# A change to a kernel

A Trainium2 kernel in Tile. Each change is traced through the code before it is run; then its result is given, and at the end why.

## The inputs

From the reference program:

~~~python
D_MODEL = 1024
BATCH = 1
SEQ = 512
DEPTH = 1
D_MIX = D_MODEL
D_LRU = D_MIX // 2
D_ATTN = D_MIX - D_LRU
LRU_BLOCKS = 8
LRU_BLOCK_W = D_LRU // LRU_BLOCKS
CONV_W = 4
LRU_C = 8.0
N_HEADS = 8
HEAD_DIM = D_ATTN // N_HEADS
MOBA_BLOCK = 256
MOBA_TOPK = 3
Q_CHUNK = 16
EPS = 1e-6
D_IN = 2 * D_LRU + 4 * D_ATTN
kernel_name = "hymba_rglru_moba_adaln_layer"
_drawn_inputs = setup_inputs
def setup_inputs(seed: int = 0) -> dict:
    key = jax.random.key(seed)
    ks = jax.random.split(key, 16)
    f32 = jnp.float32
    x = jax.random.normal(ks[0], (BATCH, SEQ, D_MODEL), f32)
    c = jax.random.normal(ks[1], (BATCH, D_MODEL), f32)
    w_ada = jax.random.normal(ks[2], (DEPTH, D_MODEL, 3 * D_MODEL), f32) * D_MODEL ** -0.5
    b_ada = jax.random.normal(ks[3], (DEPTH, 3 * D_MODEL), f32) * 0.01
    norm_g = 1.0 + 0.02 * jax.random.normal(ks[4], (DEPTH, D_MODEL), f32)
    w_in = jax.random.normal(ks[5], (DEPTH, D_MODEL, D_IN), f32) * D_MODEL ** -0.5
    conv_w = jax.random.normal(ks[6], (DEPTH, CONV_W, D_LRU), f32) * CONV_W ** -0.5
    conv_b = jax.random.normal(ks[7], (DEPTH, D_LRU), f32) * 0.01
    lru_wa = jax.random.normal(ks[8], (DEPTH, LRU_BLOCKS, LRU_BLOCK_W, LRU_BLOCK_W), f32) * LRU_BLOCK_W ** -0.5
    lru_ba = jax.random.normal(ks[9], (DEPTH, D_LRU), f32) * 0.01
    lru_wi = jax.random.normal(ks[10], (DEPTH, LRU_BLOCKS, LRU_BLOCK_W, LRU_BLOCK_W), f32) * LRU_BLOCK_W ** -0.5
    lru_bi = jax.random.normal(ks[11], (DEPTH, D_LRU), f32) * 0.01
    a0 = jax.random.uniform(ks[12], (DEPTH, D_LRU), f32, minval=0.9, maxval=0.999)
    lru_lambda = jnp.log(a0) - jnp.log1p(-a0)
    q_norm_g = 1.0 + 0.02 * jax.random.normal(ks[13], (DEPTH, HEAD_DIM), f32)
    k_norm_g = 1.0 + 0.02 * jax.random.normal(ks[14], (DEPTH, HEAD_DIM), f32)
    w_out = jax.random.normal(ks[15], (DEPTH, D_MIX, D_MODEL), f32) * D_MIX ** -0.5
    return {"x": x, "c": c, "w_ada": w_ada, "b_ada": b_ada, "norm_g": norm_g, "w_in": w_in,
            "conv_w": conv_w, "conv_b": conv_b, "lru_wa": lru_wa, "lru_ba": lru_ba,
            "lru_wi": lru_wi, "lru_bi": lru_bi, "lru_lambda": lru_lambda,
            "q_norm_g": q_norm_g, "k_norm_g": k_norm_g, "w_out": w_out}
def setup_inputs(seed=0):
    import zlib
    import numpy as np
    out = dict(_drawn_inputs(seed))
    spreads = {}
    factors = {'b_ada': 4.207,
     'norm_g': 5.327,
     'conv_b': 19.75,
     'lru_ba': 64.0,
     'lru_bi': 60.21,
     'q_norm_g': 8.0,
     'k_norm_g': 8.0}
    for name, (base, spread) in spreads.items():
        noise = np.random.default_rng([zlib.crc32(name.encode()), seed]).standard_normal(out[name].shape)
        drawn = base * np.exp(spread * noise) if base else spread * noise
        out[name] = __import__('jax').numpy.asarray(drawn.astype(out[name].dtype))
    for name, factor in factors.items():
        out[name] = (out[name] * factor).astype(out[name].dtype)
    return out
~~~

## The kernel

This version passes the check below. Parts that the changes do not touch are left out, as marked.

~~~python
from collections import deque
from contextlib import ExitStack
import concourse.bass as bass
import concourse.tile as tile
from concourse import mybir
from concourse.masks import make_identity
from concourse._compat import with_exitstack
F32 = mybir.dt.float32
F32R = mybir.dt.float32r
BF16 = mybir.dt.bfloat16
AF = mybir.ActivationFunctionType
ALU = mybir.AluOpType
AX = mybir.AxisListType
MULT, ADD, SUB, MAX = ALU.mult, ALU.add, ALU.subtract, ALU.max
P = 128
S = 512
D = 1024
KT = D // P
NT = S // P
# ... lines 20 to 30 stand in the diff
T0, TK, LEAD, NWARM, WSTEP = 15.5, 5.2, 4.0, 18, 0.35
class Buf:
    def __init__(self, name, kind, dt=F32, n=512, bank=None, t=None):
        self.name, self.kind, self.dt, self.n, self.bank, self.t = name, kind, dt, n, bank, t
        self.ops, self.state, self.prev, self.left, self.unit = [], {}, None, 0, None
    def f(self):
        return self.t.bitcast(F32)
class Op:
    def __init__(self, i, fn, costs, out_lat):
        self.i, self.fn, self.costs, self.out_lat = i, fn, costs, out_lat
        self.preds, self.succs, self.bufs = set(), [], []
        self.dl, self.start, self.fin, self.eng = None, None, None, None
class Plan:
    LAT = {"PE": 0.25, "ACT": 0.22, "DVE": 0.2, "POOL": 0.22, "DMA": 2.1}
    def __init__(self, pe_t0, window, dma_window, bias):
        self.bias = bias
        self.ops, self.pe_t, self.banks, self.wides = [], pe_t0, {}, {}
        self.window, self.dma_window = window, dma_window
    def slot(self, name, dt=F32, n=512):
        return Buf(name, "slot", dt, n)
    def bank(self, name, i):
        b = Buf(name, "bank", bank=i)
        b.prev = self.banks.get(i)
        self.banks[i] = b
        return b
    def wide(self, name, i, shape, dt=F32):
        b = Buf(name, "wide", dt, shape)
# ... lines 58 to 65 stand in the diff
            for x in lst:
                b, key = x if isinstance(x, tuple) else (x, None)
                if b.prev is not None and not b.ops:
                    o.preds.update(b.prev.ops)
                for k2, (ws, rs) in b.state.items():
                    if key is None or k2 is None or key == k2:
                        o.preds.update(ws)
                        if wr:
                            o.preds.update(rs)
                if wr:
                    if key is None:
                        b.state = {}
                    b.state[key] = ([o], [])
                else:
                    b.state.setdefault(key, ([], []))[1].append(o)
                if not b.ops or b.ops[-1] is not o:
                    b.ops.append(o)
                o.bufs.append(b)
                if b.kind == "bank":
                    o.sbuf = False
        if sbuf is not None:
            o.sbuf = sbuf
        o.preds.discard(o)
        for p in o.preds:
            p.succs.append(o)
        o.own = "PE" in costs and dl is None
        if "PE" in costs:
            o.dl = o.want = self.pe_t
            self.pe_t += costs["PE"]
        if dl is not None:
            o.dl = dl
        self.ops.append(o)
        return o
# ... lines 99 to 101 left out
    def schedule(self):
        for o in reversed(self.ops):
            c = min(o.costs.values())
            lat = max(self.LAT[e] for e in o.costs)
            best = [s.dl - (0 if "PE" in o.costs and "PE" in s.costs else lat) - c for s in o.succs]
            if o.dl is not None:
                best.append(o.dl)
            o.dl = min(best)
        for o in self.ops:
            seen = []
            for b in o.bufs:
                if b not in seen:
                    seen.append(b)
                    b.left += 1
# ... lines 116 to 124 stand in the diff
                st = o.est
                ok = True
                need = {}
                for b in o.bufs:
                    if b.kind in free and b.unit is None:
                        need[b.kind] = need.get(b.kind, 0) + 1
                if (need and "PE" not in o.costs) or "DMA" in o.costs:
                    wide = o.free if o.free is not None else self.dma_window if "DMA" in o.costs else self.window
                    st = max(st, o.dl + late - wide)
                for kind, n in need.items():
                    if kind == "slot" and o.bulk and len(free[kind]) < n + RESERVE:
                        ok = False
                        break
                    if len(free[kind]) < n:
                        ok = False
                        break
                    st = max(st, sorted(free[kind])[n - 1][0])
                if not ok:
# ... lines 143 to 149 stand in the diff
            if best is None:
                raise RuntimeError("no buffer left: " + str([[b.name for b in o.bufs] for o in ready][:5]))
            s0, o0 = best
            e0 = o0.cand[0]
            o = min((r for r in ready if getattr(r, "cand", None) and r.cand[0] == e0 and r.cand[1] <= s0 + EPS_PICK),
                    key=lambda r: r.cand[1] + ALPHA * r.dl)
            for r in ready:
                if r is not o:
                    r.cand = None
            e, s = o.cand
            o.eng, o.start, o.fin = e, s, s + o.costs[e]
# ... lines 161 to 166 stand in the diff
                if b.kind in free and b.unit is None:
                    free[b.kind].sort()
                    b.unit = free[b.kind].pop(0)[1]
            for b in o.bufs:
                b.left -= 1
                if b.left == 0 and b.kind in free:
                    free[b.kind].append((max(x.fin for x in b.ops) + 0.1, b.unit))
            ready.remove(o)
            order.append(o)
            for q in o.succs:
                q.np -= 1
# ... lines 178 to 181 left out
        order.sort(key=lambda o: (o.start, o.i))
        return order
def c_act(n, ap=0, ps=False):
    return (0.052 if ps else 0.095) + n / 1200 + 0.093 * ap
def c_dve(n, ap=0, ps=False, fast=False):
    return 0.07 + (n / 2 if fast else n) / 960 + 0.065 * ap
def c_tt(n):
    return {"DVE": c_dve(n), "POOL": 0.13 + 0.00225 * n}
def c_mm(n, k=1):
    return k * (0.0133 + n / 2400)
@with_exitstack
def hybrid_layer_kernel(ctx: ExitStack, tc, x, small, bgate, wbd, wad, w1, wp, out):
    nc = tc.nc
    act, dve, pool, pe, sp = nc.scalar, nc.vector, nc.gpsimd, nc.tensor, nc.sync
    ctx.enter_context(tc.manual_schedule())
    cp = ctx.enter_context(tc.tile_pool(name="cp", bufs=1))
    ps = ctx.enter_context(tc.tile_pool(name="ps", bufs=1, space=bass.MemoryType.PSUM))
    pl = Plan(13.0, 26.0, 40.0, {"DVE": 0.5})
    op, slot, bank, wide = pl.op, pl.slot, pl.bank, pl.wide
    def fixed(name, shape, dt=F32):
        return Buf(name, "fixed", t=cp.tile(shape, dt, name=name))
    def copy(dst, d_ap, src, s_ap, n, psum=False, scale=None, reads=(), bulk=False, bias=None):
        ap = 0 if scale is None else 1
        def fn(e):
            if e is act:
                act.activation(d_ap(), s_ap(), AF.Copy, scale=1.0 if scale is None else scale())
            elif scale is None:
                dve.tensor_copy(d_ap(), s_ap())
            else:
# ... lines 211 to 237 stand in the diff
    op(lambda e: make_identity(nc, ident.t), {"POOL": 0.6}, [], [ident])
    op(lambda e: dve.memset(ones.t, 1.0), {"DVE": 0.1}, [], [ones])
    onesr = fixed("onesr", [P, P], F32R)
    op(lambda e: dve.tensor_copy(onesr.t, ones.t), {"DVE": 0.15}, [ones], [onesr])
    op(lambda e: dve.memset(warm.t, 0.0), {"DVE": 0.1}, [], [warm])
    op(lambda e: dve.memset(nhalf.t, -0.5), {"DVE": 0.1}, [], [nhalf])
    def mk_mask(e):
        pool.memset(maskf.t, 0.0)
        pool.affine_select(maskf.t[:, 384:], maskf.t[:, 384:], pattern=[[-1, P]], compare_op=ALU.is_ge, fill=NEG,
                           base=0, channel_multiplier=1)
    op(mk_mask, {"POOL": 0.8}, [], [maskf])
    def col(base, i=0, n=1):
        return sm.t[:, base + i:base + i + n]
    cs, hb, gqk = fixed("cs", [P, 8]), fixed("hb", [P, 8]), fixed("gqk", [P, 1])
# ... lines 252 to 254 left out
        dve.scalar_tensor_tensor(cs.t, cs.t, 1.0, col(C_C, 0, 8), op0=ADD, op1=MULT)
        dve.tensor_scalar(cs.t, cs.t, 0.5, None, op0=MULT)
    op(mk_cs, {"DVE": 0.2}, [sm], [cs])
    csz = fixed("csz", [P, 8, 32])
    op(lambda e: pool.memset(csz.t, 0.0), {"POOL": 0.3}, [], [csz])
    op(lambda e: dve.tensor_copy(csz.t[:, :, 0:1], cs.t.unsqueeze(2)), {"DVE": 0.1}, [cs], [csz], sbuf=False)
# ... lines 261 to 267 left out
    op(lambda e: dve.tensor_scalar(hb.t, col(C_BA, 0, 8), 0.5, None, op0=MULT), {"DVE": 0.1}, [sm], [hb], sbuf=False)
# ... lines 269 to 278 left out
    def tiny(fn, reads, writes, n=1, rel=0.0):
# ... lines 280 to 292 left out
    xs = [wide(f"xs{i}", 2 + i, (4, S)) for i in range(2)]
    x_ring = deque([0, 1, 2, 6, 7])
    EDL = 9.0
    for t in range(NT):
        w = xw[t // 2]
        ss, r, nh = fixed(f"ss{t}", [P, 2]), fixed(f"r{t}", [P, 1]), 1 if t < 2 else 2
        for i in range(nh):
            def sq(e, t=t, w=w, ss=ss, i=i, n=D // nh):
                junk = xs[1].t.rearrange("p k s -> p (k s)")[:, (t % 2) * D + i * n:(t % 2) * D + (i + 1) * n]
                src = w.t[:, t % 2, i * n:(i + 1) * n]
                if e is act:
# ... lines 304 to 311 stand in the diff
            dve.tensor_scalar(r.t, r.t if nh == 2 else ss.t[:, 0:1], 1.0 / D, EPS, op0=MULT, op1=ADD)
        op(ms, {"DVE": 0.1 * nh}, [ss], [r], sbuf=False)
        op(lambda e, r=r: pool.tensor_tensor(r.t, r.t, nhalf.t[:, 0:1], op=ALU.pow), {"POOL": 0.5}, [nhalf], [r])
        def xr_(e, t=t, w=w, r=r):
            v = w.t[:, t % 2, :]
            dve.tensor_scalar(v, v, r.t, None, op0=MULT)
        op(xr_, {"DVE": c_dve(D, 1, fast=True)}, [r], [(w, t)])
    def x_tr(t, i):
        x_ring.rotate(-1)
        b, w = bank(f"xT{t}{i}", x_ring[-1]), xw[t // 2]
        def fn(e):
# ... lines 323 to 329 stand in the diff
             bias={})
    NA, NB = 512, NC1 - 512
    warm_ps2 = bank("warm2", 5)
    T_ = [T0 + TK * i for i in range(KT)]
    GROUPS, PEADA = ((0,), (1,), (2,), (3, 4), (5, 6), (7,)), (4, 1, 0)
    for i in range(NWARM):
        op(lambda e: [pe.matmul(warm_ps2.t[:, :P], warm.t, warm.t, start=True, stop=True) for _ in range(4)],
           {"PE": 0.4}, [warm], [warm_ps2], dl=40.0, rel=1.0 + WSTEP * i)
    pl.pe_t = 11.0
    misc = bank("misc", 3)
    acc1 = []
    gs = fixed("gs", [P, 8, 2])
    hh, hl, ada, W1 = [None] * KT, [None] * KT, {}, {}
    def load_ada(i):
        ks = GROUPS[i]
        n = len(ks)
        nd = KT // n
        acc = slot(f"ada{i}", n=256 * n)
        part = bank(f"adap{i}", PEADA[i]) if i < len(PEADA) else None
        for r in range(n):
# ... lines 350 to 356 stand in the diff
                        for j in range(4):
                            d = 4 * q + j
# ... lines 359 to 365 stand in the diff
            for j in range(nd):
                def stt(e, st=st, j=j, d=nd * r + j):
                    w, c_ = st.t[:, j * 256 * n:(j + 1) * 256 * n], cs.t[:, d:d + 1]
                    if d == 0:
                        dve.tensor_scalar(acc.t[:, :256 * n], w, c_, None, op0=MULT)
                    else:
                        dve.scalar_tensor_tensor(acc.t[:, :256 * n], w, c_, acc.t[:, :256 * n], op0=MULT, op1=ADD)
                op(stt, {"DVE": c_dve(256 * n, 1, fast=r + j == 0)}, [(st, j * 2 // nd), cs], [acc])
        for q, k in enumerate(ks):
            ada[k] = (acc, 256 * q)
    def load_w(k):
# ... lines 377 to 383 stand in the diff
                acc, c0 = ada[k2]
                for o in (0, 1):
                    pe.matmul(misc.t[:, 2 * k2 + o:2 * k2 + o + 1], acc.t[:, c0 + o * P:c0 + (o + 1) * P],
                              ones.t[:, 0:1], start=True, stop=True)
        op(mm, {"PE": 0.43 * n}, [ada[k][0], ones], [(misc, k)], dl=T_[k] - LEAD)
        g = gs.t[:, k:k + n, :]
        def mk(e):
            m = misc.t[:, 2 * k:2 * (k + n)].rearrange("p (k o) -> p k o", o=2)
            dve.tensor_tensor(g, m, gm.t[:, k:k + n, :], op=MULT)
            dve.tensor_tensor(g, g, ga_.t[:, k:k + n, :], op=ADD)
        op(mk, {"DVE": 0.25}, [(misc, k), gm, ga_], [(gs, k)], sbuf=False)
    def h_make(k):
        src = lambda: xs[k // 4].t[:, k % 4, :]
        key = next(ks[0] for ks in GROUPS if k in ks)
        sh, g = gs.t[:, k, 0:1], gs.t[:, k, 1:2]
        hf = slot(f"hf{k}")
        xkeys = [(xs[k // 4], t) for t in range(NT)]
        def mk_h(dst, e):
            if e is act:
                act.activation(dst.t, src(), AF.Identity, bias=sh, scale=g)
            else:
                dve.tensor_scalar(dst.t, src(), g, sh, op0=MULT, op1=ADD)
        op(lambda e: mk_h(hf, e), {"ACT": c_act(512, 2)}, [*xkeys, (gs, key)], [hf])
        hh[k], hl[k] = slot(f"h{k}h", F32R), slot(f"h{k}l", F32R)
        if k < 2:
            op(lambda e: mk_h(hh[k], e), {"DVE": c_dve(512, 2, fast=True)}, [*xkeys, (gs, key)], [hh[k]])
# ... lines 410 to 416 stand in the diff
        todo = [((wh, hh[k]), (wl, hh[k]), (wh, hl[k]))[i] for i in terms]
        def fn(e):
            for i, (a, b) in zip(terms, todo):
                pe.matmul(acc.t, a.t[:, c0:c0 + P], b.t, start=k == 0 and i == 0, stop=k == KT - 1 and i == 2)
        op(fn, {"PE": c_mm(512, len(terms))}, [*{t for ab in todo for t in ab}], [acc])
# ... lines 422 to 436 left out
    for k in range(KT):
# ... lines 438 to 443 left out
        for i, (j, terms) in enumerate([(j, (0, 1)) for j in range(nj)] + [(j, (2,)) for j in range(nj)]):
            mm1(k, j, terms)
            if i == 1 and k + 2 < KT:
                ks = next(g for g in GROUPS if k + 2 in g)
# ... lines 448 to 451 left out
    def w_piece(i, n=4):
        st = Buf(f"wp{i}", "stage")
        dma(lambda: sp.dma_start(st.t[:, :n * 512], wp[i, :, :n * 512]), 0.25 * n, [st])
        return [split(st, lambda j=j: st.t[:, j * 512:(j + 1) * 512], 512, f"w{i}_{j}", True) for j in range(n)]
    gacc, gbc = [], []
    GW = 60.0
    def gate_acc():
        for hf in range(2):
# ... lines 460 to 463 left out
        for i in range(4):
            st = Buf(f"wg{i}", "stage")
# ... lines 466 to 472 left out
    def gate_bc(b_):
        for hf in range(2):
            b = bank(f"gb{hf}", b_[hf])
            g_h, g_l = split(gacc[hf], lambda hf=hf: gacc[hf].t, 512, f"gas{hf}")
            def mm(e, b=b, g_h=g_h, g_l=g_l):
                pe.matmul(b.t, onesr.t, g_h.t, start=True, stop=False)
                pe.matmul(b.t, onesr.t, g_l.t, start=False, stop=True)
# ... lines 480 to 483 left out
    def z_half(accs, wk, natural, first, hooks=()):
        for a, acc in enumerate(accs):
            for j in range(4):
                kt = (0 if first else 4) + j
                wh, wl = wk[j]
                def fn(e, a=a, acc=acc, j=j, kt=kt, wh=wh, wl=wl):
                    for p, (hx, wx) in enumerate(((hh, wh), (hl, wh), (hh, wl))):
                        s0, s1 = first and j == 0 and p == 0, (not first) and j == 3 and p == 2
                        if natural:
                            pe.matmul(acc.t, hx[kt].t[:, a * P:(a + 1) * P], wx.t, start=s0, stop=s1)
                        else:
                            pe.matmul(acc.t, wx.t[:, a * P:(a + 1) * P], hx[kt].t, start=s0, stop=s1)
# ... lines 496 to 507 stand in the diff
        op(lambda e: act.activation(c.t, xl_ps[j].t, AF.Identity, bias=col(C_CB, j), scale=col(C_CW, 12 + j)),
           {"ACT": c_act(512, 2, True)}, [xl_ps[j], sm], [c])
        for lag in (1, 2, 3):
            op(lambda e, lag=lag: dve.scalar_tensor_tensor(
                c.t[:, lag:], xl_ps[j].t[:, :S - lag], col(C_CW, 4 * (3 - lag) + j), c.t[:, lag:], op0=MULT, op1=ADD),
               {"DVE": c_dve(512, 1, True)}, [xl_ps[j], sm], [c])
    def silu2(src, name):
        g = slot(name)
        op(lambda e: act.activation(g.t, src.t, AF.Tanh, scale=0.5), {"ACT": c_act(512, 0, True)}, [src], [g])
        op(lambda e: dve.scalar_tensor_tensor(g.t, g.t, 1.0, src.t, op0=ADD, op1=MULT), {"DVE": c_dve(512, 0, True)},
# ... lines 518 to 536 stand in the diff
           {"ACT": c_act(512, 2)}, [tr, sp4], [t_])
        tt(wv[j], lambda: wv[j].t, aa_[j], lambda: aa_[j].t, aa_[j], lambda: aa_[j].t, 512, MULT)
        def w_(e):
            dve.scalar_tensor_tensor(wv[j].t, wv[j].t, 1.0, t_.t, op0=ADD, op1=MULT)
            dve.memset(wv[j].t[:, 0:1], 1.0)
        op(w_, {"DVE": c_dve(512) + 0.07}, [t_], [wv[j]])
        op(lambda e: dve.scalar_tensor_tensor(ti[j].t, ti[j].t, 1.0, xc[j].t, op0=ADD, op1=MULT),
           {"DVE": c_dve(512)}, [xc[j]], [ti[j]])
    def lru_sqrt():
        def fn(e):
            for j in range(4):
                act.activation(wv[j].t, wv[j].t, AF.Sqrt, scale=1.0 / 16.0)
# ... lines 549 to 552 left out
        op(lambda e: dve.tensor_tensor_scan(c.t, aa_[j].t, w.t, 0.0, op0=MULT, op1=ADD), {"DVE": 1.13},
           [aa_[j], w], [c])
# ... lines 555 to 558 left out
    qTh, qTl, kTh, kTl = (wide(n_, i, (4, S), F32R) for i, n_ in enumerate(("qTh", "qTl", "kTh", "kTl")))
    qn = {}
    def qk_norm(src, key):
        sq = slot(f"n{key[0]}{key[1]}")
# ... lines 563 to 570 left out
        op(lambda e: pool.tensor_tensor(m.t, m.t, nhalf.t, op=ALU.pow), {"POOL": 1.65}, [nhalf], [m])
# ... lines 572 to 574 left out
    def qk_tr(key, b_):
# ... lines 576 to 578 left out
        def fn(e):
            for hp in range(4):
                pe.transpose(b.t[:, hp * P:(hp + 1) * P], s_.t[:, hp * P:(hp + 1) * P], ident.t)
        op(fn, {"PE": 0.44}, [s_, ident], [b])
        th, tl = (kTh, kTl) if which == "k" else (qTh, qTl)
        def src():
            return b.t.rearrange("p (h s) -> p h s", h=4)
        def dst(x_):
            return x_[:, :, t * P:(t + 1) * P]
        sc = (lambda: gqk.t) if which == "k" else None
        copy((th, t), lambda: dst(th.t), b, src, 512, psum=True, scale=sc, reads=[gqk])
        op(lambda e: dve.scalar_tensor_tensor(dst(tl.t), src(), gqk.t if which == "k" else 1.0, dst(th.f()),
                                              op0=MULT, op1=SUB), {"DVE": c_dve(512, 1, True)},
           [b, (th, t), gqk], [(tl, t)])
    vt, gga, ya, Pb, Tb, pv, yy, wo = [], [None] * 4, {}, {}, {}, {}, {}, []
    t_ring, u_ring = deque([1, 2]), deque([0])
# ... lines 595 to 620 stand in the diff
        op(lambda e: dve.reciprocal(st.t[:, 2:3], st.t[:, 1:2]), {"DVE": 0.08}, [(st, 1)], [(st, 2)], sbuf=False)
        def scl(e):
            if e is act:
                act.activation(p_.t[:, :n], p_.t[:, :n], AF.Copy, scale=st.t[:, 2:3])
                return
            e.tensor_scalar(p_.t[:, :n], p_.t[:, :n], st.t[:, 2:3], 1.0, op0=MULT, op1=MULT)
        op(scl, {"POOL": 0.24 + n / 1200, "DVE": c_dve(n, 1, fast=True), "ACT": c_act(n, 1)}, [(st, 2)], [p_])
        Pb[t, hp, e_] = p_
    def st_tr(a, hp):
        for e_ in range(2):
            lo, hi = Pb.pop((a, hp, e_)), Pb.pop((a + 1, hp, e_))
            for c in range((a + 2) // 2):
                b, pt = bank(f"PT{a}{hp}{e_}{c}", take(t_ring)), slot(f"pt{a}{hp}{e_}{c}")
                todo = [(256 * (kb % 2) + 128 * i, kb, p_) for kb in (2 * c, 2 * c + 1)
                        for i, p_ in enumerate((lo, hi)) if kb <= a]
                if 2 * c + 1 > a:
                    todo.append((256, a + 1, hi))
                def fn(e, b=b, todo=todo):
                    for o_, kb, p_ in todo:
                        pe.transpose(b.t[:, o_:o_ + P], p_.t[:, kb * P:(kb + 1) * P], ident.t)
                op(fn, {"PE": 0.109 * len(todo)}, [lo, hi, ident], [b])
                n = 128 * len(todo)
                copy(pt, lambda pt=pt, n=n: pt.t[:, :n], b, lambda b=b, n=n: b.t[:, :n], n, psum=True)
                Tb.setdefault((a, hp), {})[e_, c] = pt
    def st_pv(a, hp):
        if hp % 2 == 0:
            pv[a] = bank(f"pv{a}{hp}", 3)
            yy[a] = slot(f"y{a}{hp}")
        pt, b, y_, h0 = Tb.pop((a, hp)), pv[a], yy[a], 256 * (hp % 2)
        def fn(e):
            for kb in range(a + 2):
                n, o_ = (256, 0) if kb <= a else (128, 128)
                for e_ in range(2):
# ... lines 654 to 660 stand in the diff
        if hp % 2 == 1:
            ya[a, hp // 2] = split(y_, lambda: y_.t, 512, f"ya{a}{hp}")
    def unit(t, dh, c=0, cn=512, last=False):
        b = bank(f"u{t}{dh}{c}", take(u_ring))
        a = t - t % 2
        for kt in range(KT):
            wh, wl = wo[dh][kt]
            if kt < 4:
                (yh, yl_), c0 = yl[kt], t * P
            else:
                (yh, yl_), c0 = ya[a, (kt - 4) // 2], 256 * (kt % 2) + (t - a) * P
            def fn(e, wh=wh, wl=wl, yh=yh, yl_=yl_, c0=c0, kt=kt):
                for i, (y_, w) in enumerate(((yh, wh), (yl_, wh), (yh, wl))):
                    pe.matmul(b.t[:, :cn], y_.t[:, c0:c0 + P], w.t[:, c:c + cn], start=kt == 0 and i == 0,
                              stop=kt == KT - 1 and i == 2)
            op(fn, {"PE": c_mm(cn, 3)}, [wh, wl, yh, yl_], [b])
        tmp = slot(f"o{t}{dh}{c}")
        o = dh * 512 + c
        tt(tmp, lambda: tmp.t[:, :cn], b, lambda: b.t[:, :cn], gbc[dh], lambda: gbc[dh].t[:, c:c + cn], cn, MULT,
# ... lines 680 to 688 stand in the diff
        b = bank(name, take(u_ring))
        for kt in range(KT):
            wh, wl = w4[kt // 4]
            def fn(e, kt=kt, wh=wh, wl=wl):
                c0 = (kt % 4) * P
                for p, (hx, wx) in enumerate(((hh, wh), (hl, wh), (hh, wl))):
                    pe.matmul(b.t, wx.t[:, c0:c0 + P], hx[kt].t, start=kt == 0 and p == 0,
                              stop=kt == KT - 1 and p == 2)
            op(fn, {"PE": c_mm(512, 3)}, [hh[kt], hl[kt], wh, wl], [b])
        return silu2(b, name)
    for j in range(4):
        conv(j)
    for j in range(3):
# ... lines 702 to 709 stand in the diff
    z_half(qb_, w_piece(2), True, True, [None] + [lambda t=t: qk_tr(("k", t), 4 + t) for t in range(3)])
    lru_sqrt()
    z_half(qb_, w_piece(3), True, False, [lambda: qk_tr(("k", 3), 7)])
    for t in range(4):
        qk_norm(qb_[t], ("q", t))
    for j in range(4):
        lru_scan(j)
    vb = [bank(f"v{t}", zb[t]) for t in range(4)]
    z_half(vb, w_piece(8), True, True, [None] + [lambda t=t: qk_tr(("q", 3 - t), 4 + t) for t in range(3)])
    z_half(vb, w_piece(9), True, False, [lambda: qk_tr(("q", 0), 7)])
    for t in range(4):
        v_ = slot(f"vt{t}")
        copy(v_, lambda v_=v_: v_.t, vb[t], lambda t=t: vb[t].t, 512, psum=True)
# ... lines 723 to 725 left out
    def gate_tiles(i, names):
        def first(i=i):
            wk = w_piece(i, 2 * len(names))
            for h_, (lst, j) in enumerate(names):
                filler.append(lambda h_=h_, lst=lst, j=j, wk=wk: lst.__setitem__(
                    j, g_tile(wk[2 * h_:2 * h_ + 2], f"g{i}{h_}")))
        return first
    groups = [gate_tiles(10, ((gga, 0), (gga, 1))), gate_tiles(11, ((gga, 2), (gga, 3))),
              gate_tiles(12, ((gg, 3),))]
    def fill():
        if not filler and groups:
# ... lines 737 to 750 stand in the diff
            for j in range(4):
# ... lines 752 to 759 stand in the diff
        fill()
    u_ring = deque([4, 5, 0])
    unit(1, 0)
    unit(1, 1)
# ... lines 764 to 766 left out
    handle = {"PE": pe, "ACT": act, "DVE": dve, "POOL": pool, "DMA": sp}
    n = 0
    for o in pl.schedule():
        for b in o.bufs:
            if b.t is None:
# ... lines 772 to 776 left out
                else:
                    w = b.n if b.kind == "slot" else 2048
                    b.t = cp.tile([P, w], b.dt, name=f"{b.name}_{n}", tag=f"{b.kind}{b.unit}", bufs=1)
        o.fn(handle[o.eng])
def kernel(**inputs):
    import numpy as np
    import concourse.bacc as _bacc
    from concourse.bass_utils import run_bass_kernel_spmd as _run
    A = {n: np.asarray(v) for n, v in inputs.items()}
    x = np.ascontiguousarray(A["x"][0])
    w_ada, w_in, w_out = A["w_ada"][0], A["w_in"][0], A["w_out"][0]
    b_ada = A["b_ada"][0]
# ... lines 789 to 805 stand in the diff
    wad = np.concatenate([wa_ss[:3].reshape(3, P, 2048), pairs.reshape(4, P, 2048), wa_ss[7:].reshape(1, P, 2048)])
    w1 = w_in.reshape(KT, P, 3072)[:, :, :NC1]
    wi = w_in.reshape(KT, P, 3072).transpose(1, 0, 2)
    def group(w):
        w = w.reshape(P, -1, 2048)
        return [w[:, i] for i in range(w.shape[1])]
    def tiles(c, n=2):
        t = np.zeros((P, 2, 1024), np.float32)
        for i in range(n):
            t[:, i] = wi[:, :, c + i * P:c + (i + 1) * P].reshape(P, -1)
        return [t.reshape(P, 2048)]
# ... lines 817 to 824 left out
    for name, a in (("x", x), ("small", small), ("bgate", bgate), ("wbd", wbd), ("wad", wad), ("w1", w1), ("wp", wp)):
        a = np.ascontiguousarray(a)
        arrays[f"in_{name}_dram"] = a
        args.append(nc.dram_tensor(f"in_{name}_dram", a.shape, mybir.dt.from_np(a.dtype), kind="ExternalInput").ap())
    args.append(nc.dram_tensor("out_0_dram", (S, D), F32, kind="ExternalOutput").ap())
# ... lines 830 to 833 left out
~~~

## The check

Each version is built for the chip and then run in the instruction-level simulator with its race detector on. The run must end, and the outputs must be finite and agree with the reference within bounds. A version can fail by a data race, a semaphore race, a deadlock, NaN or inf, wrong values, a read of memory that it has not written, or a refusal by the build. The simulator fills memory that was never written with NaN and refuses most reads of bytes that still belong to an earlier tile. Tile gives a tile its slot at its first write; tiles of one tag take their slots in the order in which the code first writes them, while other ready work may be reordered; a deadlock over slots is found when the kernel is built. The race detector takes semaphore waits and drains, with what follows from them, as order. Queue order serves between TensorE's matmuls and transposes, except in the row-tile case below; on another engine it does not order a compute instruction's write after an earlier compute instruction's read, whatever the distance. It also counts as data races, when nothing orders them, two engines on one PSUM bank and 32-partition quadrant, reads included; two matmuls from different row tiles of one tiling mode into one bank and quadrant; and two Pool instructions in which different Q7 cores both read or both write the same 16 partitions, the cores being counted from each operand's start partition. A wait on an engine's compute instruction covers its earlier compute instructions. Most reads of SBUF or PSUM bytes last written under another tensor's name are refused, padding included.

## Change 1, to the kernel above

~~~diff
--- before.py
+++ after.py
@@ -20,11 +20,11 @@
 NH = 8
 EPS = 1e-6
 NEG = -3.0e38
-C_C, C_BSH, C_BSC, C_NG, C_CW, C_CB, C_BA, C_BI, C_LAM, C_GQ, C_GK = 0, 8, 16, 24, 32, 48, 52, 56, 60, 64, 65
+C_C, C_BSH, C_BSC, C_NG, C_CW, C_CB, C_BA, C_LAM, C_GQ, C_GK = 0, 8, 16, 24, 32, 48, 52, 60, 64, 65
 NCOL = 66
 NSLOT = 71
 RESERVE = 10
-SAME = 0.13
+SAME, SWITCH = 0.13, 0.1
 EPS_PICK, ALPHA = 0.2, 0.1
 NSTAGE = 3
 NC1 = 896
@@ -58,8 +58,9 @@
         b.unit, b.prev = i, self.wides.get(i)
         self.wides[i] = b
         return b
-    def op(self, fn, costs, reads=(), writes=(), out_lat=None, dl=None, rel=0.0, window=None, sbuf=None, bulk=False, bias=None):
+    def op(self, fn, costs, reads=(), writes=(), out_lat=None, dl=None, rel=0.0, window=None, sbuf=None, bulk=False, bias=None, mode="full"):
         o = Op(len(self.ops), fn, costs, out_lat)
+        o.mode = mode
         o.bulk, o.bias = bulk, self.bias if bias is None else bias
         o.est, o.sbuf, o.free = rel, True, window
         for lst, wr in ((reads, False), (writes, True)):
@@ -116,9 +117,9 @@
             o.bufs = seen
             o.np = len(o.preds)
         free = {"slot": [(0.0, i) for i in range(NSLOT)], "stage": [(0.0, i) for i in range(NSTAGE)]}
-        eng = {"PE": 0.0, "ACT": 0.0, "DVE": 0.0, "POOL": 0.0, "DMA": 2.0}
+        eng = {"PE": 0.0, "ACT": 0.0, "DVE": 0.0, "POOL": 0.0, "DMA": 1.0}
         ready = [o for o in self.ops if o.np == 0]
-        order, port, late = [], 0.0, 0.0
+        order, port, late, mode = [], 0.0, 0.0, "full"
         while ready:
             best = None
             for o in ready:
@@ -143,7 +144,8 @@
                     continue
                 e, s = min(((e, max(st, eng[e], port if self.locks(o, e) else 0.0)) for e in o.costs),
                            key=lambda es: es[1] + o.costs[es[0]] + o.bias.get(es[0], 0.0))
-                key = (s, o.dl)
+                if e == "PE" and o.mode != mode:
+                    s += SWITCH
                 o.cand = (e, s)
                 if best is None or s < best[0]:
                     best = (s, o)
@@ -161,6 +163,8 @@
             eng[e] = o.fin
             if self.locks(o, e):
                 port = o.fin
+            if e == "PE":
+                mode = o.mode
             if e == "PE" and o.own:
                 late = max(0.0, s - o.want)
             for b in o.bufs:
@@ -211,27 +215,29 @@
                 dve.tensor_scalar(d_ap(), s_ap(), scale(), None, op0=MULT)
         return op(fn, {"ACT": c_act(n, ap, psum), "DVE": c_dve(n, ap, psum, not psum)}, [src, *reads], [dst],
                   bulk=bulk, bias=bias)
-    def tt(dst, d_ap, a, a_ap, b, b_ap, n, alu, psum=False):
+    def tt(dst, d_ap, a, a_ap, b, b_ap, n, alu, psum=False, dve_only=False):
         def fn(e):
             e.tensor_tensor(d_ap(), a_ap(), b_ap(), op=alu)
-        costs = {"DVE": c_dve(n, ps=True)} if psum else c_tt(n)
+        costs = {"DVE": c_dve(n)} if psum or dve_only else c_tt(n)
         return op(fn, costs, [a, b], [dst])
-    def split(src, s_ap, n, name, bulk=False):
+    def split(src, s_ap, n, name, bulk=False, dve_only=False):
         h, l = slot(name + "h", F32R, n), slot(name + "l", F32R, n)
         copy(h, lambda: h.t[:, :n], src, s_ap, n, bulk=bulk)
-        tt(l, lambda: l.t[:, :n], src, s_ap, h, lambda: h.f()[:, :n], n, SUB)
+        tt(l, lambda: l.t[:, :n], src, s_ap, h, lambda: h.f()[:, :n], n, SUB,
+           dve_only=dve_only)
         return h, l
-    def dma(fn, mb, writes, **kw):
+    def dma(fn, mb, writes, extra=0.0, **kw):
         ndma[0] += 1
         if ndma[0] < 45 and "dl" not in kw:
             kw["dl"] = 0.001 * ndma[0]
-        return op(lambda e: fn(), {"DMA": 0.05 + mb * 2.55}, [], writes, out_lat=2.0, **kw)
+        return op(lambda e: fn(), {"DMA": 0.05 + mb * 2.55 + extra}, [], writes, out_lat=2.0, **kw)
     ndma = [0]
     sm = fixed("sm", [P, NCOL])
     dma(lambda: sp.dma_start(sm.t, small), 0.06, [sm])
     xw = [wide(f"x{i}", i, (2, D)) for i in range(2)]
     for t in range(NT):
-        dma(lambda t=t: sp.dma_start(xw[t // 2].t[:, t % 2, :], x[t * P:(t + 1) * P, :]), 0.5, [(xw[t // 2], t)])
+        dma(lambda t=t: sp.dma_start(xw[t // 2].t[:, t % 2, :], x[t * P:(t + 1) * P, :]), 0.5, [(xw[t // 2], t)],
+            1.0 if t == 2 else 0.1)
     ident, ones = fixed("ident", [P, P]), fixed("ones", [P, P])
     maskf = fixed("maskf", [P, 512])
     warm, nhalf = fixed("warm", [P, 128], BF16), fixed("nhalf", [P, 8])
@@ -304,8 +310,8 @@
                     act.activation(junk, src, AF.Square, accum_out=ss.t[:, i:i + 1])
                 else:
                     dve.scalar_tensor_tensor(junk, src, 1.0, src, op0=MULT, op1=MULT, accum_out=ss.t[:, i:i + 1])
-            op(sq, {"ACT": c_act(D // nh, 1) + 0.1, "DVE": c_dve(D // nh) + 0.1}, [(w, t)],
-               [(xs[1], ("j", t % 2, i)), (ss, i)])
+            op(sq, {"ACT": c_act(D // nh, 1) + 0.1 * nh, "DVE": c_dve(D // nh) + 0.15}, [(w, t)],
+               [(xs[1], ("j", t % 2, i)), (ss, i)], bias={})
         def ms(e, ss=ss, r=r, nh=nh):
             if nh == 2:
                 dve.tensor_tensor(r.t, ss.t[:, 0:1], ss.t[:, 1:2], op=ADD)
@@ -323,7 +329,7 @@
             for k in range(4):
                 c0 = (4 * i + k) * P
                 pe.transpose(b.t[:, k * P:(k + 1) * P], w.t[:, t % 2, c0:c0 + P], ident.t)
-        op(fn, {"PE": 0.45}, [(w, t), ident], [b], dl=EDL + t + 0.5 * i)
+        op(fn, {"PE": 0.45}, [(w, t), ident], [b], dl=EDL + t + 7.0 * i)
         src = lambda: b.t.rearrange("p (k s) -> p k s", k=4)
         dst = lambda: xs[i].t[:, :, t * P:(t + 1) * P]
         copy((xs[i], t), dst, b, src, 512, psum=True, reads=[(xs[i], ("j", u, h)) for u in (0, 1) for h in (0, 1)] if i else [],
@@ -350,7 +356,8 @@
             st = Buf(f"st{i}{r}", "stage")
             for q in range(2):
                 dma(lambda st=st, q=q, r=r: sp.dma_start(st.t[:, q * 1024:(q + 1) * 1024],
-                                                         wad[ks[0] + r, :, q * 1024:(q + 1) * 1024]), 0.5, [(st, q)])
+                                                         wad[ks[0] + r, :, q * 1024:(q + 1) * 1024]), 0.5, [(st, q)],
+                    (0.1, 0.3, 0.1)[i] if i < 3 else 0.0)
             if part is not None:
                 for q in range(2):
                     def mm(e, q=q, st=st):
@@ -359,7 +366,7 @@
                             pe.matmul(part.t[32 * j:32 * j + 32, :256], csz.t[:, d, :],
                                       st.t[:, d * 256:(d + 1) * 256], start=q == 0, stop=q == 1,
                                       tile_position=(0, 32 * j))
-                    op(mm, {"PE": 0.64}, [(st, q), csz], [part], dl=T_[ks[0]] - 5 + q)
+                    op(mm, {"PE": 0.55}, [(st, q), csz], [part], dl=T_[ks[0]] - 5 + q, mode="col32")
                 op(lambda e: act.activation(acc.t[:, :256], part.t[:, :256], AF.Copy), {"ACT": c_act(256, 0, True)},
                    [part], [acc], dl=T_[ks[0]] - 3.5)
                 continue
@@ -377,7 +384,8 @@
         a, b = slot(f"wa{k}"), slot(f"wb{k}", n=NB)
         dma(lambda: sp.dma_start(a.t, w1[k, :, :512]), 0.25, [a])
         dma(lambda: sp.dma_start(b.t[:, :NB], w1[k, :, 512:]), 0.25 * NB / 512, [b])
-        W1[k] = (split(a, lambda: a.t, 512, f"wA{k}"), split(b, lambda: b.t[:, :NB], NB, f"wB{k}"))
+        W1[k] = (split(a, lambda: a.t, 512, f"wA{k}", dve_only=k < 2),
+                 split(b, lambda: b.t[:, :NB], NB, f"wB{k}", dve_only=k < 2))
     def gs_make(k, n):
         def mm(e):
             for k2 in range(k, k + n):
@@ -410,7 +418,7 @@
         else:
             op(lambda e: act.activation(hh[k].t, hf.t, AF.Copy) if e is act else dve.tensor_copy(hh[k].t, hf.t),
                {"ACT": c_act(512), "DVE": c_dve(512, fast=True)}, [hf], [hh[k]])
-        tt(hl[k], lambda: hl[k].t, hf, lambda: hf.t, hh[k], lambda: hh[k].f(), 512, SUB)
+        tt(hl[k], lambda: hl[k].t, hf, lambda: hf.t, hh[k], lambda: hh[k].f(), 512, SUB, dve_only=k < 2)
     def mm1(k, j, terms):
         g, c0 = (0, j * P) if j < 4 else (1, (j - 4) * P)
         acc, (wh, wl) = acc1[j], W1[k][g]
@@ -496,12 +504,9 @@
                 op(fn, {"PE": c_mm(512, 3)}, [hh[kt], hl[kt], wh, wl], [acc])
             if a < len(hooks) and hooks[a] is not None:
                 hooks[a]()
-    wbs = []
-    for i in range(2):
-        b = slot(f"wbd{i}")
-        dma(lambda b=b, i=i: sp.dma_start(b.t.rearrange("p (j c) -> p j c", c=P), wbd[:, 4 * i:4 * i + 4, :]), 0.25,
-            [b], dl=35.0)
-        wbs.append(split(b, lambda b=b: b.t, 512, f"wbd{i}"))
+    wb_ = slot("wbd")
+    dma(lambda: sp.dma_start(wb_.t, wbd), 0.25, [wb_], dl=35.0)
+    wbh, wbl = split(wb_, lambda: wb_.t, 512, "wbd")
     xc, gg, ti, aa_, wv, yl = ([None] * 4 for _ in range(6))
     def conv(j):
         c = xc[j] = slot(f"xc{j}")
@@ -518,19 +523,23 @@
            [src], [g])
         return g
     def gates(j, b_):
-        pr, pi = bank(f"pr{j}", b_[0]), bank(f"pi{j}", b_[1])
+        pb = [bank(f"pr{j}{i}", b_[i]) for i in range(2)]
         xs_h, xs_l = split(xc[j], lambda: xc[j].t, 512, f"xcs{j}")
-        for (w_h, w_l), b in zip(wbs, (pr, pi)):
-            def mm(e, w_h=w_h, w_l=w_l, b=b):
-                for i, (w, v_) in enumerate(((w_h, xs_h), (w_l, xs_h), (w_h, xs_l))):
-                    pe.matmul(b.t, w.t[:, j * P:(j + 1) * P], v_.t, start=i == 0, stop=i == 2)
-            op(mm, {"PE": c_mm(512, 3)}, [w_h, w_l, xs_h, xs_l], [b])
+        def mm(e):
+            for i, (w, v_) in enumerate(((wbh, xs_h), (wbl, xs_h), (wbh, xs_l))):
+                for q in range(2):
+                    r = slice(64 * q, 64 * q + 64)
+                    pe.matmul(pb[q].t, w.t[r, j * P:(j + 1) * P], v_.t[r, :], start=i == 0, stop=i == 2)
+        op(mm, {"PE": c_mm(512, 3)}, [wbh, wbl, xs_h, xs_l], pb, mode="row")
         tr, t_ = slot(f"tr{j}"), slot(f"t_{j}")
         ti[j], aa_[j], wv[j] = slot(f"ti{j}"), slot(f"aa{j}"), slot(f"wv{j}")
-        op(lambda e: act.activation(tr.t, pr.t, AF.Tanh, bias=hb.t[:, j:j + 1], scale=0.5), {"ACT": c_act(512, 1, True)},
-           [pr, hb], [tr])
-        op(lambda e: act.activation(ti[j].t, pi.t, AF.Tanh, bias=hb.t[:, 4 + j:5 + j], scale=0.5),
-           {"ACT": c_act(512, 1, True)}, [pi, hb], [ti[j]])
+        for i, dst in enumerate((tr, ti[j])):
+            for q in range(2):
+                def th(e, i=i, q=q, dst=dst):
+                    r = slice(64 * i, 64 * i + 64)
+                    act.activation(dst.t[64 * q:64 * q + 64, :], pb[q].t[r, :], AF.Tanh,
+                                   bias=hb.t[r, 2 * j + q:2 * j + q + 1], scale=0.5)
+                op(th, {"ACT": c_act(512, 1, True)}, [(pb[q], i), hb], [(dst, q)])
         op(lambda e: act.activation(aa_[j].t, tr.t, AF.Exp, bias=sn4.t[:, j:j + 1], scale=sn4.t[:, j:j + 1]),
            {"ACT": c_act(512, 2)}, [tr, sn4], [aa_[j]])
         op(lambda e: act.activation(t_.t, tr.t, AF.Tanh, bias=sp4.t[:, j:j + 1], scale=sp4.t[:, j:j + 1]),
@@ -595,26 +604,34 @@
     def take(ring):
         ring.rotate(-1)
         return ring[-1]
-    def st_qk(a, hp):
-        for t in (a + 1, a):
-            n = (t + 1) * P
-            bb = [bank(f"S{t}{hp}{e_}", 4 + 2 * (t - a) + e_) for e_ in range(2)]
-            def fn(e, t=t, n=n, bb=bb):
-                for i, (x_, y_) in enumerate(((qTh, kTh), (qTh, kTl), (qTl, kTh))):
-                    for e_ in range(2):
-                        r = slice(64 * e_, 64 * e_ + 64)
-                        pe.matmul(bb[e_].t[:, :n], x_.t[r, hp, t * P:(t + 1) * P], y_.t[r, hp, 0:n], start=i == 0,
-                                  stop=i == 2)
-            op(fn, {"PE": 0.1 + c_mm(n, 3)}, [(qTh, t), (qTl, t)]
-               + [(x_, i) for x_ in (kTh, kTl) for i in range(t + 1)], bb)
+    def st_qk(a, hps):
+        for hp in hps:
+            bb = {}
             for e_ in range(2):
-                softmax(t, hp, e_, n, bb[e_])
-    def softmax(t, hp, e_, n, b):
+                if a:
+                    for t in (a + 1, a):
+                        bb[t, e_] = (bank(f"S{t}{hp}{e_}", 4 + 2 * (t - a) + e_), 0)
+                else:
+                    b = bank(f"S{hp}{e_}", 4 + 2 * (hp - hps[0]) + e_)
+                    bb[1, e_], bb[0, e_] = (b, 0), (b, 2 * P)
+            for t in (a + 1, a):
+                n = (t + 1) * P
+                def fn(e, t=t, n=n, hp=hp, bb=bb):
+                    for i, (x_, y_) in enumerate(((qTh, kTh), (qTh, kTl), (qTl, kTh))):
+                        for e_ in range(2):
+                            r, (b, c0) = slice(64 * e_, 64 * e_ + 64), bb[t, e_]
+                            pe.matmul(b.t[:, c0:c0 + n], x_.t[r, hp, t * P:(t + 1) * P], y_.t[r, hp, 0:n],
+                                      start=i == 0, stop=i == 2)
+                op(fn, {"PE": c_mm(n, 3)}, [(qTh, t), (qTl, t)] + [(x_, i) for x_ in (kTh, kTl) for i in range(t + 1)],
+                   [(bb[t, e_][0], t) for e_ in range(2)], mode="row")
+                for e_ in range(2):
+                    softmax(t, hp, e_, n, *bb[t, e_])
+    def softmax(t, hp, e_, n, b, c0):
         st = fixed(f"st{t}{hp}{e_}", [P, 3])
         p_ = slot(f"P{t}{hp}{e_}")
-        op(lambda e: dve.tensor_tensor_reduce(p_.t[:, :n], b.t[:, :n], maskf.t[:, 512 - n:], -1.0, -NEG, op0=ADD,
-                                              op1=ALU.min, accum_out=st.t[:, 0:1]),
-           {"DVE": c_dve(n) + 0.08}, [b, maskf], [p_, (st, 0)])
+        op(lambda e: dve.tensor_tensor_reduce(p_.t[:, :n], b.t[:, c0:c0 + n], maskf.t[:, 512 - n:], -1.0, -NEG,
+                                              op0=ADD, op1=ALU.min, accum_out=st.t[:, 0:1]),
+           {"DVE": c_dve(n) + 0.08}, [(b, t), maskf], [p_, (st, 0)])
         op(lambda e: act.activation(p_.t[:, :n], p_.t[:, :n], AF.Exp, bias=st.t[:, 0:1], scale=-1.0,
                                     accum_out=st.t[:, 1:2]),
            {"ACT": c_act(n, 2)}, [(st, 0)], [p_, (st, 1)])
@@ -654,7 +671,7 @@
                     hd = 2 * hp + e_
                     pe.matmul(b.t[64 * e_:64 * e_ + 64, h0 + o_:h0 + o_ + n], vt[kb].t[:, hd * 64:(hd + 1) * 64],
                               pt[e_, kb // 2].t[:, 256 * (kb % 2):256 * (kb % 2) + n], start=kb == 0, stop=kb == a + 1)
-        op(fn, {"PE": 0.33 + 0.44 * (a + 1)}, [*pt.values(), *vt[:a + 2]], [(b, hp)])
+        op(fn, {"PE": 0.26 + 0.435 * (a + 1)}, [*pt.values(), *vt[:a + 2]], [(b, hp)], mode="col")
         op(lambda e: dve.scalar_tensor_tensor(y_.t[:, h0:h0 + 256], b.t[:, h0:h0 + 256], 0.5,
                                               gga[hp].t[:, a * P:(a + 2) * P], op0=MULT, op1=MULT),
            {"DVE": c_dve(256)}, [(b, hp), gga[hp]], [(y_, hp)])
@@ -680,9 +697,7 @@
            psum=True)
         xr = slot(f"xr{t}{dh}{c}")
         dma(lambda: sp.dma_start(xr.t[:, :cn], x[t * P:(t + 1) * P, o:o + cn]), 0.25 * cn / 512, [xr], window=12.0)
-        add = tt(tmp, lambda: tmp.t[:, :cn], xr, lambda: xr.t[:, :cn], tmp, lambda: tmp.t[:, :cn], cn, ADD)
-        if last:
-            del add.costs["POOL"]
+        tt(tmp, lambda: tmp.t[:, :cn], xr, lambda: xr.t[:, :cn], tmp, lambda: tmp.t[:, :cn], cn, ADD, dve_only=last)
         op(lambda e: sp.dma_start(out[t * P:(t + 1) * P, o:o + cn], tmp.t[:, :cn]), {"DMA": 0.7 * cn / 512}, [tmp], [],
            out_lat=2.0, dl=pl.pe_t + 3.0)
     def g_tile(w4, name):
@@ -702,8 +717,8 @@
         gg[j] = silu2(gl_ps[j], f"gg{j}")
     zb = [3, 0, 1, 2]
     kb_ = [bank(f"k{t}", zb[t]) for t in range(4)]
-    z_half(kb_, w_piece(0), True, True, [None, None, lambda: gates(0, (4, 5)), lambda: gates(1, (6, 7))])
-    z_half(kb_, w_piece(1), True, False, [None, lambda: gates(2, (4, 5)), lambda: gates(3, (6, 7))])
+    z_half(kb_, w_piece(0), True, True, [None, None, None, lambda: (gates(0, (4, 5)), gates(1, (6, 7)))])
+    z_half(kb_, w_piece(1), True, False, [None, None, lambda: (gates(2, (4, 5)), gates(3, (6, 7)))])
     for t in range(4):
         qk_norm(kb_[t], ("k", t))
     qb_ = [bank(f"q{t}", zb[t]) for t in range(4)]
@@ -737,14 +752,14 @@
             groups.pop(0)()
         if filler:
             filler.popleft()()
-    items = [(a, hp) for a in (2, 0) for hp in range(4)]
+    items = [(2, (hp,)) for hp in range(4)] + [(0, (0, 1)), (0, (2, 3))]
     st_qk(*items[0])
     fill()
     for i in range(len(items)):
         if i + 1 < len(items):
             st_qk(*items[i + 1])
         fill()
-        if i < 3:
+        if i != 3:
             fill()
         if i == 2:
             gate_bc((3, 3))
@@ -752,8 +767,11 @@
                 lru_out(j)
             for dh in range(2):
                 wo.append(w_piece(13 + 2 * dh) + w_piece(14 + 2 * dh))
-        st_tr(*items[i])
-        st_pv(*items[i])
+        a, hps = items[i]
+        for hp in hps:
+            st_tr(a, hp)
+        for hp in hps:
+            st_pv(a, hp)
         if i == 3:
             filler += [lambda t=t, dh=dh: unit(t, dh) for t in (3, 2) for dh in (0, 1)]
     while filler:
@@ -789,17 +807,15 @@
     def cols(v):
         return v.reshape(-1, P).T
     cw = A["conv_w"][0]
+    gate_b = np.concatenate([A[n][0].reshape(NH, 64).T for n in ("lru_ba", "lru_bi")])
     small = np.concatenate(
         [cols(A["c"][0]), cols(b_ada[:D]), cols(b_ada[D:2 * D]), cols(A["norm_g"][0])]
         + [cols(cw[i]) for i in range(4)]
-        + [cols(A["conv_b"][0]), cols(A["lru_ba"][0]), cols(A["lru_bi"][0]), cols(A["lru_lambda"][0]),
+        + [cols(A["conv_b"][0]), gate_b, cols(A["lru_lambda"][0]),
            cols(np.tile(A["q_norm_g"][0], 2)), cols(np.tile(A["k_norm_g"][0], 2))], axis=1)
     bgate = b_ada[2 * D:].reshape(1, D)
-    wbd = np.zeros((P, 8, P), np.float32)
-    for i, w in enumerate((A["lru_wa"][0], A["lru_wi"][0])):
-        for j in range(4):
-            wbd[:64, 4 * i + j, :64] = w[2 * j]
-            wbd[64:, 4 * i + j, 64:] = w[2 * j + 1]
+    wbd = np.concatenate([np.stack(A[n][0], axis=1).reshape(64, 4, 2, 64) for n in ("lru_wa", "lru_wi")], axis=3)
+    wbd = wbd.transpose(2, 0, 1, 3).reshape(P, 512)
     wa = w_ada.reshape(KT, P, 3, KT, P)
     wa_ss = wa[:, :, :2].transpose(3, 1, 0, 2, 4)
     pairs = wa_ss[3:7].reshape(2, 2, P, 2, 4, 256).transpose(0, 3, 2, 4, 1, 5)
~~~

### Trace

1. Hunks in order.
- `C_BI` goes and `SWITCH` arrives; `op` gains `mode`.
- `schedule` starts DMA at 1.0 and adds `SWITCH` to a PE candidate in a new mode.
- `tt`, `split` and `dma` gain `dve_only` and `extra`. The x loads, `sq`, `x_tr`, ada loads, `load_w` and `h_make` get new costs, deadlines or engine limits.
- `wbd` shrinks to one slot [128,512]. `gates` becomes row-tiled over `pb[0]`, `pb[1]`, with four half-height Tanh instructions.
- `st_qk` takes `hps`; for a=0 the scores of t=1 and t=0 share a bank. `softmax` gains `c0`.
- `st_pv` and `unit` get new costs. The gate calls move. `items` has six entries and fills change.
- On the host, `small` and `wbd` are rebuilt.

2. Host layout of `wbd`. `np.stack(A[n][0], axis=1)` turns (8,64,64) into (64 in, 8 blocks, 64 out). The reshape gives [in, j, q, out], and `axis=3` places wa in columns 0-63 and wi in 64-127. `transpose(2, 0, 1, 3).reshape(P, 512)` puts partition 64q+in against column 128j+64·gate+out. The read `w.t[r, j*P:(j+1)*P]` with r=64q.. is therefore block 2j+q, and `v_.t[r, :]` holds its input channels. The product is right, with gate i on output partitions 64i to 64i+63.

3. Biases. `gate_b` is (64,8) over (64,8), giving partition 64i+out and column 2j+q, in columns 52 to 59. `C_LAM` stays 60. `hb` takes 0.5 times the eight columns from `C_BA`, and `bias=hb.t[r, 2 * j + q:2 * j + q + 1]` reads exactly that partition and column. The total stays `NCOL = 66`.

4. Is `gates` safe in PSUM? q=0 uses rows 0-63 and `pb[0]`; q=1 uses rows 64-127 and `pb[1]`. The banks are 4/5 or 6/7, so two row tiles never share a bank. Each bank has `start=i == 0` once and three accumulating matmuls. The Trainium skill's PSUM page makes the row-tile rule one of bank and quadrant, and the different banks satisfy it.

5. The Tanh reads `pb[q].t[r, :]` from partition 64i and writes `dst.t[64 * q:64 * q + 64, :]`, so start partitions differ between input and output for i≠q. Both are 64 high, from 0 or 64, and the bias starts with the input. Writes (dst,0) and (dst,1) fill all 128 rows before Exp reads `tr` unkeyed. The read key i matches the matmul's key None through `k2 is None`. No unwritten bytes are read.

6. `wb_.t` is a slot 512 wide and `wbd` is [128,512], so the DMA fits, and `split` covers all 512 columns. `dve_only` leaves a nonempty cost dictionary. `last` now removes POOL exactly as the deleted line did. `bias={}` is not None, so `o.bias.get` still works. `key` in `schedule` is no longer needed.

7. Values in the shared a=0 bank. hp=0: `bb[1, e_], bb[0, e_] = (b, 0), (b, 2 * P)`. t=1 fills columns 0-255 and t=0 fills 256-383, with e_=0 on bank 4 and e_=1 on bank 5; hp=1 takes 6 and 7. Each t is one emitted function, so a second `start` clears bits only after the other group has finished. Can DVE read t=1 while PE writes t=0? It is one tensor, and Tile serializes same-bank accesses by two engines. If the plan's order is sound, the sum and the bank conflict are fine.

8. Is the plan's order sound? In `op`, the previous bank holder is respected only by `if b.prev is not None and not b.ops: o.preds.update(b.prev.ops)`. For hp=0, the t=1 matmul comes first, with `b.ops` empty, and receives the predecessors. The t=1 softmax is appended next. Then comes the t=0 matmul: `b.ops` is nonempty, so the first test is skipped. Its key is 0 and the state holds key 1, so `key is None or k2 is None or key == k2` is false. It gets no predecessor from the bank, neither the old holder nor the t=1 matmul.

9. What remains for that t=0 operation is `(qTh, t), (qTl, t)` and key 0 of kTh and kTl. The last of these comes from `qk_tr(("q", 0), 7)` in the second half of v, before any attention. The four t=0 operations (hp 0 to 3) are therefore ready about when (2,(0,)) starts, although hp=0 and hp=2 both belong to banks 4 and 5, after four rounds of a=2.

10. Does another gate in `schedule` hold them? `need` counts only kinds in `free` (slot and stage); a bank is neither. `(need and "PE" not in o.costs) or "DMA" in o.costs` excludes PE, so no window applies. `o.est` starts at `rel` = 0. Only `cand[1] + ALPHA * dl` favours earlier work, and only among PE candidates with start at most `s0 + EPS_PICK`. With `SWITCH` 0.1, a PE gap of roughly 0.3 us pulls a t=0 operation forward.

11. Are there such gaps? `fill` is called once before the loop, then twice for i=0 and i=1, which uses all five gate tiles by i=1. Those tiles share one bank, `u_ring = deque([0])`, each waiting on the Tanh and the DVE read of the previous. `st_tr(2, hp)` alternates two banks, 1 and 2, each waiting on a copy, and `S` banks wait on softmax. At i=2 and i=3 no new filler exists until `filler += [... unit ...]`. A 0.3 us gap over these rounds is very likely, though the exact schedule cannot be computed by hand.

12. Consequence of an early t=0 for hp=0, say between (2,(1,)) and (2,(2,)). The bank tile for S00 is created and written. The next bank-4 tile, from (2,(2,)), must wait for S00's release. S00's t=1 matmul, and t=1's DVE read, are placed after the a=2 readers through `b.prev.ops`. That t=1 matmul stands behind (2,(2,)) on the PE queue, so the release never arrives. If instead an old holder still has later emitted users on PE's chain, S00 itself waits on them. hp=2 pulled ahead of hp=0's t=1 makes the same cycle. The tile() lines for banks are left out, but a bank number has one physical place, and slots are taken at first write.

13. `st_pv` also uses keys (b, hp), yet its second half needs the `pt` copies of a later head, so a real chain holds it back. The a=2 branch makes a bank per t, so each first operation carries `prev`. Only the new a=0 branch lacks a chain.

14. Weighing: host layouts, gate row tiles, the Tanh halves and the flags close. The remaining fault is the missing bank predecessor on the a=0, t=0 scores. It is schedule-dependent but exposed through a long stretch with likely PE gaps. If met, it ends as a slot cycle at build; otherwise the version passes. The forecast is a deadlock, with real room for a pass.

Verdict before the run: it deadlocks (chance of passing: 40 in 100).

### Result

The version deadlocked.

~~~text
DeadlockException: Deadlock detected!
Tile xr300_365_1944 (needed by I-1945, InstDMACopy from kernel.py::699) is waiting for a slot of tag 'slot6' of pool 'cp' (bufs=1); all of that tag's slots are held by ti3_191_1060.
Tile S220_321_1737 (needed by I-1739, InstMatmult from kernel.py::623) is waiting for a slot of tag 'b4' of pool 'ps' (bufs=1); all of that tag's slots are held by S00_281_1553.
If the tiles on a line above must be live at the same time, raise bufs= for their tag or give some of them another tag.
  line 846, in kernel: with tile.TileContext(nc) as tc:
~~~

## Trying a fix

Step 8 found it, step 12 its outcome: S00_281_1553 holds tag b4 while S220_321_1737, needed by I-1739, waits. The slot6 wait of xr300 on ti3 is likely a consequence. Every keyed operation needs the old holder's operations as predecessors; dropping `not b.ops` also covers the pv bank.

~~~diff
--- before.py
+++ after.py
@@ -67,5 +67,5 @@
             for x in lst:
                 b, key = x if isinstance(x, tuple) else (x, None)
-                if b.prev is not None and not b.ops:
+                if b.prev is not None:
                     o.preds.update(b.prev.ops)
                 for k2, (ws, rs) in b.state.items():
~~~

The t=0 scores of hp=0 now follow every bank 4 and 5 user of a=2, and those of hp=2 follow both rounds of hp=0. Either t may come first in its bank without a cycle. Added predecessors are always earlier in code, so the graph stays acyclic. The altered plan, a separate slot6 fault, or a hidden race remain possible; the slot wait most likely vanishes with the bank cycle. Chance of passing: 84 in 100.

The patched version passed the check.

The run confirms that giving keyed accesses the old holder's operations removes the deadlock, the `slot6` wait included; the patched version was not run on a chip. The patch cures the fault by ordering each t=0 score behind the bank's old holder. It also gives the second half of `st_pv` the edge to the old holder of bank 3 that it lacked.

## Why change 1 failed

The condition in `op` gave the previous holder's operations only to the first access of a bank object, and a later key that matches no state got no edge. That comes from the code. Before the change each t had its own bank tile with an unkeyed write, so its first write took those operations and its reads followed that write.

On a chip. The build stops while the instructions are being ordered, so no program exists and nothing reaches a chip.

The trace in hindsight. Step 8 decided it: the t=0 matmul "gets no predecessor from the bank". Step 12's example, an early t=0 for hp=0 "between (2,(1,)) and (2,(2,))", fits the message. One detail of step 1 is false: `unit` gets no new costs, since `c_dve` ignores `ps` and `dve_only=last` leaves the cost that the deleted line left, as step 6 says. Step 13 is also false where it says that "a real chain holds it back" and that only the a=0 branch lacks one: the `pt` copies depend on the transposes and on banks 1 and 2, not on the old holder of bank 3, so the second half of `st_pv` had the same missing edge. The messages do not show that it was met.

Steps 10 and 11 guessed the PE gap of "roughly 0.3 us"; the result settles that the early placement happened, not the size of the gap. Step 12 noted that the bank tile() lines are left out; the tag `b4` with `bufs=1` settles that. Its variant with hp=2 ahead was never seen. The second wait, on `slot6`, was not foreseen; it is gone in the patched version, which bears out reading it as a consequence.

To carry over. When a change gives one reused bank several keyed writers, check that every key, not only the first operation, inherits the dependency on the bank's previous holder. In a planner that reorders ready work, a later key with no such edge can open the tile early and close a slot cycle.
